# A change to a kernel

A Trainium2 kernel in Tile. Each change is traced through the code before it is run; then its result is given, and at the end why.

## The inputs

From the reference program:

~~~python
D_MODEL = 1024
BATCH = 1
SEQ = 256
DEPTH = 1
GRID_W = 64
CTX_LEN = 256
N_MOD = 6
NORM_EPS = 1e-6
MIX_WIDTH = D_MODEL
RET_HEADS = 4
RET_WIDTH = MIX_WIDTH // 2
RET_DV = RET_WIDTH // RET_HEADS
RET_DK = RET_DV // 2
RET_CHUNK = 128
DIFF_HEADS = 4
DIFF_WIDTH = MIX_WIDTH - RET_WIDTH
DIFF_DV = DIFF_WIDTH // DIFF_HEADS
DIFF_D = DIFF_DV // 2
Q_BLOCK = 128
ROPE_DIM = RET_DK
ROPE_BASE = 10000.0
RET_QK_COLS = RET_HEADS * RET_DK
IN_SPLITS = (RET_QK_COLS, 2 * RET_QK_COLS, 2 * RET_QK_COLS + RET_WIDTH, 2 * RET_QK_COLS + 2 * RET_WIDTH, 2 * RET_QK_COLS + 2 * RET_WIDTH + DIFF_WIDTH, 2 * RET_QK_COLS + 2 * RET_WIDTH + 2 * DIFF_WIDTH)
IN_COLS = 2 * RET_QK_COLS + 2 * RET_WIDTH + 3 * DIFF_WIDTH
PEER_HEADS = 8
PEER_NKEYS = 128
PEER_N_EXPERTS = PEER_NKEYS * PEER_NKEYS
PEER_QDIM = 256
PEER_HALF = PEER_QDIM // 2
PEER_TOPK = 16
PEER_BLOCK = 128
DEPTH_2 = 2
N_A = DEPTH_2 // 2
N_B = DEPTH_2 - N_A
CONV_W = 3
N_HEADS = 8
HEAD_DIM = D_MODEL // N_HEADS
def setup_inputs(seed=0):
    out = dict(first_inputs(seed))
    for name, value in second_inputs(seed + 1).items():
        if name != "x":
            out[name + "_2"] = value
    return out
def setup_inputs(seed=0):
    import zlib
    import numpy as np
    out = dict(_drawn_inputs(seed))
    spreads = {}
    factors = {'norm1_g': 5.726,
     'norm2_g': 8.0,
     'ret_norm_g': 8.0,
     'diff_qk_norm_g': 8.0,
     'diff_lambda': 4.098,
     'diff_norm_g': 8.0,
     'norm_mem_2': 8.0,
     'norm_memkv_2': 8.0,
     'norm_ffn_2': 3.593,
     'norm_final_2': 2.81,
     'kv_norm_2': 8.0}
    for name, (base, spread) in spreads.items():
        noise = np.random.default_rng([zlib.crc32(name.encode()), seed]).standard_normal(out[name].shape)
        drawn = base * np.exp(spread * noise) if base else spread * noise
        out[name] = __import__('jax').numpy.asarray(drawn.astype(out[name].dtype))
    for name, factor in factors.items():
        out[name] = (out[name] * factor).astype(out[name].dtype)
    return out
~~~

## The kernel

This version passes the check below. Parts that the changes do not touch are left out, as marked.

~~~python
from contextlib import ExitStack
import numpy as np
import concourse.bass as bass
import concourse.tile as tile
from concourse import mybir
F32 = mybir.dt.float32
F32R = mybir.dt.float32r
I32 = mybir.dt.int32
U32 = mybir.dt.uint32
AF = mybir.ActivationFunctionType
OP = mybir.AluOpType
AX = mybir.AxisListType
PSUM = bass.MemoryType.PSUM
DRAM = bass.MemoryType.DRAM
P = 128
T = 256
D = 1024
KC = 8
EPS = 1e-6
NCH = 128
NKC_FF = 22
LAM_INIT = 0.8 - 0.6
BANKS = {"mm": 3, "sc": 2, "aux": 2, "pair": 2, "fill": 1}
RATE = 1.5
DECAY = (2, 15, 10, 'h', ('g', 0))
SOON = 1
PLACE_K = 4
RAW2 = 3
MRAW = 4
# ... lines 30 to 40 stand in the diff
POS = 40
MEMK = 4
NORM1 = 0
BYP = 2
CADD = 'vector'
MIXLO = 'v'
RETLO = 'v'
AHEAD = 1
MID = 1
# ... lines 50 to 56 stand in the diff
    def __init__(self, ctx, tc, io):
        self.ctx, self.tc, self.nc, self.io = ctx, tc, tc.nc, io
        self.const = ctx.enter_context(tc.tile_pool(name="const", bufs=1))
        self.wpool = ctx.enter_context(tc.tile_pool(name="weights", bufs=2))
        self.psfill = ctx.enter_context(tc.tile_pool(name="psfill", bufs=1, space=PSUM))
        self.lo_turn = 0
        self.folding = []
        self.filler = self.steady = iter(())
        self.rate, self.due = RATE, 0
        self.adder = self.nc.gpsimd
        self.lo_plan = "v"
    def pool(self, ctx, name, bufs=1, **kw):
        return ctx.enter_context(self.tc.tile_pool(name=name, bufs=bufs, **kw))
    def banks(self, ctx, name):
        self.ps = ctx.enter_context(self.tc.tile_pool(name="psum" + name, bufs=2, space=PSUM))
    def psum(self, shape, tag="mm"):
        pool = self.psfill if tag == "fill" else self.ps
        return pool.tile(shape, F32, name=tag, tag=tag, bufs=BANKS[tag])
    def after(self, ins, other):
        self.tc.add_manual_dep(ins.ins, other.ins.name,
                               mybir.DependencyInfo(mybir.DependencyClass.NoSync, mybir.DependencyReason.DATA),
                               reason="order")
    def raw(self, src, pool=None, tag="raw", bufs=3):
        t = (pool or self.wpool).tile([P, 1024], F32, name=tag, tag=tag, bufs=bufs)
        self.nc.sync.dma_start(t, src)
        return t
    def split_w(self, raw, pool, pre, plan=None):
        nc = self.nc
        w = raw.shape[1]
        hi = pool.tile([P, w], F32R, name=pre + "hi", tag=pre + "hi", bufs=3)
        lo = pool.tile([P, w], F32R, name=pre + "lo", tag=pre + "lo", bufs=2 if pre == "w" else 3)
        self.hi_copy = nc.scalar.copy(hi, raw)
        if plan is None:
            plan = self.lo_plan[self.lo_turn % len(self.lo_plan)]
            self.lo_turn += 1
        (nc.vector if plan == "v" else nc.gpsimd).tensor_sub(lo, raw, hi)
        return hi, lo
    def weight(self, src, lo=None):
        if lo is None:
            self.due += self.rate
            while self.due >= 1:
                next(self.steady, None)
                self.due -= 1
        return self.split_w(self.raw(src), self.wpool, "w", lo)
    def mm3(self, out, pairs, first=True, last=True, late=False):
        nc = self.nc
        n = len(pairs)
        order = [(s, i) for s in range(3) for i in range(n)]
        if late:
            order.sort(key=lambda si: (si[1], si[0]))
        for j, (s, i) in enumerate(order):
            wh, wl, xh, xl = pairs[i]
            a, b = ((wh, xh), (wl, xh), (wh, xl))[s]
            self.matmul = nc.tensor.matmul(out, a, b, start=first and j == 0, stop=last and j == 3 * n - 1)
    def fill(self, n):
        for _ in range(n):
            next(self.filler, None)
    def at(self, place):
        self.fill(PLACES.get(place, 0))
        for _ in range(DECAY.count(place)):
            next(self.decaying)
    def block(self, out, src, x, cols=slice(None), lo=None, late=False, w=None):
        wh, wl = w or self.weight(src, lo)
        self.mm3(out, [(wh[:, k * P:(k + 1) * P], wl[:, k * P:(k + 1) * P],
                        x[0][:, k, cols], x[1][:, k, cols]) for k in range(KC)], late=late)
    def natural(self, tag, srcs, toks, done, lo=None):
        for _ in self.natural_steps(tag, srcs, toks, done, lo):
            pass
    def natural_steps(self, tag, srcs, toks, done, lo=None):
        nc = self.nc
        for n in range(len(srcs) // 2):
            outs = [self.psum([P, 2, T], tag) for _ in range(len(toks) // 2)]
            for q in range(2):
                wh, wl = self.weight(srcs[2 * n + q], lo)
                for i, (xh, xl) in enumerate(toks):
                    for kk in range(4):
                        k = 4 * q + kk
                        w = slice(kk * T, kk * T + T)
                        for s, (a, b) in enumerate(((xh, wh), (xl, wh), (xh, wl))):
                            self.matmul = nc.tensor.matmul(outs[i // 2][:, i % 2], a[:, k, :], b[:, w],
# ... lines 137 to 141 left out
                yield
# ... lines 143 to 177 left out
    def tracked_norm(self, pool, tag, bank="aux", urgent=False, last=None, **kw):
        last = not urgent if last is None else last
        s = self.psum([P, T], bank)
# ... lines 181 to 193 left out
    def modulated(self, pool, tags, x, r, A, Bv, h, cols):
        nc = self.nc
        for k in range(KC):
            t = pool.tile([P, T], F32, name="modt", tag=tags[k % len(tags)], bufs=2)
            nc.vector.scalar_tensor_tensor(t, x[:, k], A[:, k:k + 1], r, op0=OP.mult, op1=OP.mult)
# ... lines 199 to 215 left out
    def constants(self):
        nc, io, c = self.nc, self.io, self.const
        self.ident = c.tile([P, P], F32, name="ident")
        self.iota = c.tile([P, P], F32, name="iota")
# ... lines 220 to 228 left out
    def load_constants(self):
        nc, io = self.nc, self.io
        for t, name in ((self.ident, "ident"), (self.bmod, "b_mod"), (self.iota, "iota")):
# ... lines 232 to 240 left out
    def mod_group(self, pool, g):
# ... lines 242 to 259 left out
        def turn():
# ... lines 261 to 263 left out
            nc.vector.tensor_tensor(self.mod[:, 4 * g:4 * g + 4, :], tr,
                                    self.bmod[:, 4 * g:4 * g + 4, None].to_broadcast([P, 4, 2]), op=OP.add)
# ... lines 266 to 269 left out
    def mod_rest(self, pool, groups):
# ... lines 271 to 278 left out
        for g, half in ((g, half) for g in groups for half in range(2)):
            acc = pool.tile([P, 512], F32, name="macc", tag="macc", bufs=2)
            for k in range(KC):
# ... lines 282 to 290 left out
                yield
            c0 = 16 + 8 * g + 4 * half
            late.append((acc, slice(c0, c0 + 4)))
        for _ in range(4):
            yield
# ... lines 296 to 308 left out
    def decay(self, pool, M):
# ... lines 310 to 312 left out
        nc.sync.dma_start(d, io["decay"][None, :].to_broadcast([P, 8]))
# ... lines 314 to 332 left out
        yield
        for h in range(4):
# ... lines 335 to 343 left out
            yield
    def lam(self, pool, ls):
        nc, io = self.nc, self.io
        lp = self.load(pool, "lam", [P, 4, 64], src=io["lam"][None].to_broadcast([P, 4, 64]))
# ... lines 348 to 354 left out
    def mixer(self):
        nc, io, tc = self.nc, self.io, self.tc
        with ExitStack() as ctx:
# ... lines 358 to 364 left out
            with ExitStack() as c1:
                p1 = self.pool(c1, "mix1")
                ctxT = p1.tile([P, KC, T], F32, name="ctxT")
                self.filler = self.mem_ahead(fpool, p1)
# ... lines 369 to 371 left out
                self.mod_start(p1)
                self.at("s")
                self.lam(p1, ls)
                self.decaying = self.decay(p1, M)
                for g in range(4):
                    self.mod_group(p1, g)
# ... lines 378 to 384 left out
                r1 = self.norm(p1, self.x, "nr", bufs=2)
                r2 = self.norm(p1, ctxT, "nr", bufs=2)
# ... lines 387 to 389 left out
                bx = p1.tile([P, KC, 2], F32, name="bx")
                nc.vector.tensor_copy(bx, self.mod[:, 0:8, :])
                self.modulated(p1, ("modt",), self.x, r1, ax, bx[:, :, 0], h, X)
# ... lines 393 to 395 left out
                gates = [self.psum([P, 2, T]) for _ in range(2)]
# ... lines 397 to 400 left out
                self.modulated(p1, ("modt",), ctxT, r2, ac, bx[:, :, 1], h, C)
# ... lines 402 to 405 left out
                for _ in self.decaying:
# ... lines 407 to 440 left out
            def turned(z, kq):
                for (q, _), out in zip(z, kq):
                    self.rope_out(pool, q[:, :T], out[:, :T], cos, sin)
                return kq
            def weigh(hd, kq):
                dk, dq = kq
                es = []
                for tt in range(2):
                    e, rs = [], pool.tile([P, 6], F32, name="dsm", tag="dsm", bufs=3)
                    for p in range(2):
                        s = self.psum([P, 2 * T], "sc")
                        nc.tensor.matmul(s, dq[p * 64:p * 64 + 64, tt * P:(tt + 1) * P],
# ... lines 453 to 462 left out
            def apply(hd, es):
                aT = pool.tile([P, 4, 2, P], F32, name="aT", tag="aT", bufs=1)
                for tt, e in enumerate(es):
# ... lines 466 to 468 left out
                    nc.scalar.copy(aT[:, :, tt], tr)
# ... lines 470 to 492 left out
            rk = [pool.tile([P, 2 * T], F32, name="rk", tag="dk", bufs=2) for _ in range(2)]
            rq = [pool.tile([P, T], F32, name="rq", tag="dq", bufs=2) for _ in range(2)]
# ... lines 495 to 538 left out
            for _ in self.steady:
# ... lines 540 to 542 left out
            self.fill(20)
# ... lines 544 to 551 left out
                nc.vector.scalar_tensor_tensor(self.x[:, m], o, gate[:, m:m + 1], self.x[:, m],
                                               op0=OP.mult, op1=OP.add)
                self.track(self.x[:, m], m, ("hdy", "hna"))
                self.at(("o", m))
    def head_squared(self, pool, y):
        nc = self.nc
        ys = pool.tile([P, T], F32, name="hdy", tag="hdy", bufs=2)
        sq = pool.tile([P, T], F32, name="hna", tag="hna", bufs=2)
        nc.scalar.activation(sq, y, AF.Square)
        nc.vector.tensor_copy(ys, y)
        return ys, sq
    def head_norm(self, pool, y, g, out=None):
        nc = self.nc
        ys, sq = y
        s = self.psum([P, T], "aux")
        nc.tensor.matmul(s, self.ones, sq, start=True, stop=True)
        r = self.rstd(pool, s, P, "hn", a=sq, bufs=2)
        if out is None:
            out = ys
        nc.vector.scalar_tensor_tensor(out, ys, g, r, op0=OP.mult, op1=OP.mult)
        return out
    def squared(self, pool, o, n):
        nc = self.nc
        w = n * T
        q = pool.tile([P, w], F32, name=f"qkq{n}", tag=f"qkq{n}", bufs=2)
        sq = pool.tile([P, w], F32, name=f"qkr{n}a", tag=f"qkr{n}a", bufs=1)
        nc.scalar.copy(q, o)
        nc.scalar.activation(sq, q, AF.Square)
        return q, sq
    def qk_norm(self, pool, z, bd, g, out, n):
        nc = self.nc
        q, sq = z
        w = n * T
        s = self.psum([P, w], "aux")
        nc.tensor.matmul(s, bd, sq, start=True, stop=True)
        r = self.rstd(pool, s, 64, f"qkr{n}", (P, w), a=sq)
        if n == 2:
            nc.vector.scalar_tensor_tensor(out[:, T:], q[:, T:], g, r[:, T:], op0=OP.mult, op1=OP.mult)
        nc.vector.scalar_tensor_tensor(q[:, :T], q[:, :T], g, r[:, :T], op0=OP.mult, op1=OP.mult)
    def peer(self):
        nc, io = self.nc, self.io
        with ExitStack() as ctx:
            self.banks(ctx, "peer")
            big = self.pool(ctx, "slots")
            pool = self.pool(ctx, "peer")
            slots = big.tile([P, NCH, T], F32, name="slots")
            h = (pool.tile([P, KC, T], F32R, name="h2h"), pool.tile([P, KC, T], F32R, name="h2l"))
            space = slots[:, FREE:, :].rearrange("p c t -> p (c t)")
            at = [0]
            def take(n):
                a = space[:, at[0]:at[0] + n]
                at[0] += n
                assert at[0] <= (NCH - FREE) * T
                return a
            gctx = ExitStack()
            gpool = self.pool(gctx, "gates")
            a2 = self.scale_of(4, G_NORM2, 0, 2)
            self.modulated(gpool, ("gel", "glo"), self.x, self.r0, a2, self.mod[:, 24:32, 0], h, slice(None))
            keys = take(2048).rearrange("p (a n) -> p a n", a=16)
            nc.sync.dma_start(keys, io["keys"])
            sel = [take(3 * P).rearrange("p (a n) -> p a n", a=3) for _ in range(2)]
            selT = gpool.tile([P, 2, T], F32, name="selT")
            gate_hi, gate_ratio = gpool.tile([P, T], F32, name="gatehi"), self.r0
            qs = [take(T) for _ in range(4)]
            S = [take(4 * P).rearrange("p (a n) -> p a n", a=4) for _ in range(8)]
            def query(j):
                o = self.psum([P, T])
                self.block(o, io["w_query"][j], h)
                q = qs[j % 4]
                nc.scalar.copy(q, o)
                return q
            sps = []
            def scores(j, q):
                if j % 4 == 0:
                    sps[:] = [self.psum([P, 2, 4, P], "pair")]
                for tt in range(2):
                    nc.tensor.matmul(sps[0][:, tt, j % 4], q[:, tt * P:(tt + 1) * P], keys[:, j],
                                     start=True, stop=True)
                if j % 4 == 3:
                    for tt in range(2):
# ... lines 632 to 643 stand in the diff
                z = sets[tt]
                Sx = S[2 * hp + tt]
                v = z["v"].rearrange("p (a n) -> p a n", a=4)
                iu = z["iu"].rearrange("p (a n) -> p a n", a=4)
                w = z["w"].rearrange("p (a n) -> p a n", a=4)
                for i in range(4):
                    nc.vector.max(v[:, i, 0:8], Sx[:, i])
                    nc.vector.max_index(iu[:, i, 0:8], v[:, i, 0:8], Sx[:, i])
                    nc.vector.match_replace(w[:, i], v[:, i, 0:8], Sx[:, i], LOWEST)
# ... lines 653 to 668 stand in the diff
                    nc.vector.max_index(pu[:, i, 0:8], best[:, i, 0:8], cf[:, i])
                    nc.vector.match_replace(w2[:, i], best[:, i, 0:8], cf[:, i], LOWEST)
# ... lines 671 to 684 stand in the diff
                    nc.vector.tensor_tensor(one, one, ii[:, :, side, None, :].to_broadcast([P, 2, 16, 16]),
                                            op=OP.mult)
# ... lines 687 to 694 stand in the diff
                    e = sel[tt][:, 2].rearrange("p (h n) -> p h n", h=8)
                    top = b[:, :, 0:1].to_broadcast([P, 8, 16])
                    nc.vector.tensor_tensor(e, b, top, op=OP.subtract)
                    ex = nc.scalar.activation(e, e, AF.Exp)
                    self.after(ex, behind)
                    behind = ex
                for tt in range(2):
                    st = stats[tt]
                    e = sel[tt][:, 2].rearrange("p (h n) -> p h n", h=8)
                    nc.vector.tensor_reduce(st[:, 0:8], e, axis=AX.X, op=OP.add)
                    nc.vector.reciprocal(st[:, 8:16], st[:, 0:8])
                    nc.vector.tensor_tensor(e, e, st[:, 8:16, None].to_broadcast([P, 8, 16]), op=OP.mult)
            def turn():
                for tt in range(2):
                    cols = slice(tt * P, (tt + 1) * P)
                    tr = self.psum([P, 3, P], "pair")
                    for i in range(3):
                        nc.tensor.transpose(tr[:, i], sel[tt][:, i], self.ident)
                    nc.scalar.copy(selT[:, :, cols], tr[:, 0:2])
                    hi, ratio = gate_hi[:, cols], gate_ratio[:, cols]
                    nc.scalar.copy(hi.bitcast(F32R), tr[:, 2])
                    low, inv = stats[tt][:, 0:P], stats[tt][:, P:]
                    nc.vector.tensor_sub(low, tr[:, 2], hi)
                    nc.vector.tensor_scalar(inv, hi, 1e-36, None, op0=OP.max)
                    nc.vector.reciprocal(inv, inv)
                    nc.vector.tensor_mul(ratio, low, inv)
            def routing():
# ... lines 722 to 727 stand in the diff
                q = ahead
# ... lines 729 to 744 stand in the diff
                    yield A, Bt
            def group(g, done):
                ts = slice(g * TG, g * TG + TG)
                o = self.psum([P, TG, 2, P], "pair")
                for j in range(2):
                    while len(ready) < AHEAD and (part := next(parts, None)):
                        ready.append(part)
                    A, Bt = ready.pop(0)
                    for i in range(2):
                        nc.tensor.matmul(o[:, 2 * j + i], A[:, i], Bt[:, i], start=True, stop=True)
                lo = gpool.tile([P, TG, P], F32, name="glo", tag="glo", bufs=2)
                nc.scalar.copy(lo, o[:, :, 1])
                if done:
                    nc.vector.tensor_add(lo[:, :, :done], o[:, :, 0, :done], lo[:, :, :done])
                    sl = slots[:, :done, ts].rearrange("p c t -> p t c")
                    getattr(nc, GMUL).tensor_mul(sl, lo[:, :, :done], sl)
# ... lines 761 to 771 stand in the diff
                if half >= 2 * R1 - 1:
                    want = min(NG, -(-NG * (half - 2 * R1 + 2) // (NCH - 2 - 2 * R1)))
                    while gdone < want:
                        group(gdone, done)
                        gdone += 1
            for cp in range(NCH // 2):
                self.lo_plan = UPLAN if cp < R1 else GPLAN
                o = self.psum([P, 2, T])
                for i in range(2):
                    self.block(o[:, i], io["peer_u"][2 * cp + i], h)
                    if i == 0 and MID:
                        groups(2 * cp - 1, 2 * cp)
                if cp == NCH // 2 - 1:
                    first = self.weight(io["peer_v"][0])
                tau = gdone * TG
                sl = slots[:, 2 * cp:2 * cp + 2, :]
                if tau < T:
                    gelu = nc.scalar.activation(sl[:, :, tau:], o[:, :, tau:], AF.Gelu)
# ... lines 790 to 796 stand in the diff
                if cp == RT:
                    turn()
                groups(2 * cp, 2 * cp + 2)
            self.lo_plan = "v"
            gctx.close()
            pool = self.pool(ctx, "experts")
            acc = [self.psum([P, 2, 512], "pair") for _ in range(2)]
            if "mod_dbg" not in io:
                self.steady, self.rate = self.mod_rest(pool, (3,)), 1
            def chunk(c):
                w = self.weight(io["peer_v"][c]) if c else first
                a = pool.tile([P, T], F32R, name="acth", tag="acth", bufs=2)
                b = pool.tile([P, T], F32R, name="actl", tag="actl", bufs=2)
                nc.scalar.copy(a, slots[:, c])
                nc.vector.tensor_sub(b, slots[:, c], a)
                return a, b, w
            def product(c, th, a, b, w):
                tsl = slice(th * P, th * P + P)
                for s, (x, wt) in enumerate(((a, w[0]), (b, w[0]), (a, w[1]))):
                    for dh in range(2):
                        nc.tensor.matmul(acc[th][:, dh], x[:, tsl], wt[:, dh * 512:dh * 512 + 512],
                                         start=c == 0 and s == 0, stop=c == NCH - 1 and s == 2)
            def collect(th):
                tsl = slice(th * P, th * P + P)
                for q in range(4):
                    e = nc.scalar.copy if th or q % 2 else nc.vector.tensor_copy
                    e(ot[:, th, q * T:(q + 1) * T], acc[th][:, q // 2, q % 2 * T:q % 2 * T + T])
                for q in range(2):
                    tr = self.psum([P, 4, P])
                    for i in range(4):
                        k = 4 * q + i
                        nc.tensor.transpose(tr[:, i], ot[:, th, k * P:(k + 1) * P], self.ident)
                    for i in range(4):
                        k = 4 * q + i
                        nc.vector.scalar_tensor_tensor(self.x[:, k, tsl], tr[:, i], gate[:, k:k + 1],
                                                       self.x[:, k, tsl], op0=OP.mult, op1=OP.add)
            gate = self.mod[:, 40:48, 0]
            ot = slots[:, 0:8, :].rearrange("p (a c) t -> p a (c t)", a=2)
            for c in range(NCH - 2):
                if c == POS:
                    self.positions(pool)
                parts = chunk(c)
                for th in range(2):
                    product(c, th, *parts)
            for _ in self.steady:
                pass
            ends = [(c, chunk(c)) for c in (NCH - 2, NCH - 1)]
            for c, parts in ends:
                product(c, 0, *parts)
            product(ends[0][0], 1, *ends[0][1])
            collect(0)
            product(ends[1][0], 1, *ends[1][1])
            collect(1)
    def mem_kv(self, pool, mpool, l, key, value, norm=None):
        nc, io = self.nc, self.io
        if l == 0:
            first = self.weight(io["mem_wk"][0, 0], "v")
        hm = [pool.tile([P, KC, T], F32R, name="hm" + c, tag="hm" + c, bufs=1) for c in "hl"]
        m = mpool.tile([P, KC, T], F32, name="memx", tag="memx", bufs=1)
        for k in range(0, KC, MEMK):
            nc.sync.dma_start(m[:, k:k + MEMK], io["memT"][:, k:k + MEMK])
        for k in range(KC):
            self.gain_chunk(m[:, k], G_MEMKV + l, k, hm[0][:, k], hm[1][:, k])
        if norm is None:
            acc = pool.tile([P, T], F32, name="mracc", tag="mracc", bufs=1)
            nc.vector.tensor_mul(acc, m[:, 0], m[:, 0])
            for k in range(1, KC):
                sq = pool.tile([P, T], F32, name="mrsq", tag="mrsq", bufs=2)
                nc.vector.tensor_mul(sq, m[:, k], m[:, k])
                nc.vector.tensor_add(acc, acc, sq)
        else:
            r, rn = norm()
        yield
        for m2 in range(4):
            o = self.psum([P, 2, T], "fill")
            for i in range(2):
                self.block(o[:, i], io["mem_wk"][l, 2 * m2 + i], hm, lo=FILL_LO, late=m2 == i == 0,
                           w=first if l == m2 == i == 0 else None)
                if norm is None and m2 == 0 and i == 0:
                    s = self.psum([P, T], "aux")
# ... lines 877 to 883 left out
                yield
        toks = [(hm[0][:, :, i * P:(i + 1) * P], hm[1][:, :, i * P:(i + 1) * P]) for i in range(2)]
        yield from self.natural_steps("fill", [io["mem_wv"][l, q] for q in range(8)], toks,
# ... lines 887 to 898 left out
    def key_out(self, out, o, r):
        self.nc.vector.tensor_mul(out, o, r[:, None, :].to_broadcast([P, 2, T]))
# ... lines 901 to 903 left out
    def mem_ahead(self, pool, mpool):
# ... lines 905 to 916 left out
        yield from self.mem_kv(pool, mpool, 0, put(0, self.key_out), put(1, self.value_out))
# ... lines 918 to 964 left out
    def mem_attn(self, l, kv):
        nc, io = self.nc, self.io
        with ExitStack() as ctx:
# ... lines 968 to 972 left out
            def query(hd):
# ... lines 974 to 981 left out
                nc.vector.scalar_tensor_tensor(q, o, 1.0 / 16.0, r[:, None, :].to_broadcast([P, 2, T]),
# ... lines 983 to 986 left out
            def weigh(hd, q):
                ps = []
                for tt in range(2):
                    s = self.psum([P, T], "sc")
                    t = slice(tt * P, (tt + 1) * P)
# ... lines 992 to 995 left out
            def turned(ps):
                pT = [pool.tile([P, 2, 2, P], F32R, name="pT" + c, tag="pT" + c, bufs=2) for c in "hl"]
                for tt, p in enumerate(ps):
# ... lines 999 to 1001 left out
                    nc.scalar.copy(pT[0][:, :, tt], tr)
                    nc.vector.tensor_sub(pT[1][:, :, tt], tr, pT[0][:, :, tt])
# ... lines 1004 to 1023 left out
            def rest():
                pT = turned(ps)
                yield
                apply(3, pT)
            self.residual_l(io["mem_wo"][l], cat, 6, rest())
    def residual_l(self, blocks, act, ready=0, rest=None):
# ... lines 1030 to 1034 left out
        if rest is not None:
            for m in range(EARLY):
                if m == EARLY - 1:
                    next(rest)
                begun.append((self.psum([P, T]), self.weight(blocks[m])))
                part(m, *begun[m], range(ready))
            next(rest, None)
# ... lines 1042 to 1050 left out
    def conv_mixer(self, hook):
        nc, io = self.nc, self.io
        with ExitStack() as ctx:
# ... lines 1054 to 1057 left out
            def gate(m, o, b):
                cu = pool.tile([P, 2, T], F32, name="cu", tag="cu", bufs=2)
                nc.vector.tensor_mul(cu, o, r[:, None, :].to_broadcast([P, 2, T]))
# ... lines 1061 to 1096 left out
    def swiglu(self, l):
        nc, io = self.nc, self.io
        with ExitStack() as ctx:
# ... lines 1100 to 1103 left out
            for m in range(NKC_FF):
# ... lines 1105 to 1110 left out
                nc.vector.tensor_mul(gu, o, r[:, None, :].to_broadcast([P, 2, T]))
# ... lines 1112 to 1133 left out
    def positions(self, pool):
# ... lines 1135 to 1137 left out
        nc.sync.dma_start(pi, io["positions"].to_broadcast([R, T]))
# ... lines 1139 to 1161 left out
    def moba(self):
        nc, io = self.nc, self.io
        with ExitStack() as ctx:
# ... lines 1165 to 1209 left out
            def weigh(hd, q):
                ps = []
                for tt in range(2):
                    w = (tt + 1) * P
                    s = self.psum([P, T], "sc")
                    nc.tensor.matmul(s[:, :w], q[:, tt * P:(tt + 1) * P], kT[:, hd, :w], start=True, stop=True)
                    sm = pool.tile([P, T], F32, name="msk", tag="msk", bufs=2)
                    nc.vector.tensor_add(sm[:, :w], s[:, :w], mask[:, tt, :w])
                    ps.append(self.softmax(pool, sm[:, :w], w, "bs"))
                return ps
            def pturned(ps):
                pT = pool.tile([P, 3, P], F32, name="pT", tag="pT", bufs=2)
                tr = self.psum([P, 3, P], "aux")
                for tt, p in enumerate(ps):
                    for j in range(tt + 1):
                        nc.tensor.transpose(tr[:, 2 * j + tt - j], p[:, j * P:(j + 1) * P], self.ident)
# ... lines 1226 to 1249 left out
            def rest():
                pT = pturned(ps)
                yield
# ... lines 1253 to 1267 left out
def build(tc, io, parts=("mixer", "peer", "second")):
    nc = tc.nc
    with ExitStack() as ctx:
# ... lines 1271 to 1280 left out
        else:
            nc.sync.dma_start(b.x, io["xT"])
            with ExitStack() as c0:
                b.banks(c0, "x")
                b.sums = b.pool(c0, "ahead")
                if "second" in parts:
                    b.filler = b.mem_ahead(b.sums, b.sums)
                    b.fill(20)
# ... lines 1289 to 1298 left out
        if "second" in parts:
            with ExitStack() as c2:
# ... lines 1301 to 1303 left out
                side = b.pool(c2, "side")
                kv1, b.filler = b.mem_fill(kvp, side, 1)
# ... lines 1306 to 1312 left out
                b.fill(20)
# ... lines 1314 to 1332 left out
def shape_constants():
    f = np.float32
    c = {"ident": np.eye(P, dtype=f), "iota": np.broadcast_to(np.arange(P, dtype=f), (P, P))}
# ... lines 1336 to 1400 left out
~~~

## The check

Each version is built for the chip and then run in the instruction-level simulator with its race detector on. The run must end, and the outputs must be finite and agree with the reference within bounds. A version can fail by a data race, a semaphore race, a deadlock, NaN or inf, wrong values, a read of memory that it has not written, or a refusal by the build. The simulator fills memory that was never written with NaN and refuses most reads of bytes that still belong to an earlier tile. Tile gives a tile its slot at its first write; tiles of one tag take their slots in the order in which the code first writes them, while other ready work may be reordered; a deadlock over slots is found when the kernel is built. The race detector takes semaphore waits and drains, with what follows from them, as order. Queue order serves between TensorE's matmuls and transposes, except in the row-tile case below; on another engine it does not order a compute instruction's write after an earlier compute instruction's read, whatever the distance. It also counts as data races, when nothing orders them, two engines on one PSUM bank and 32-partition quadrant, reads included; two matmuls from different row tiles of one tiling mode into one bank and quadrant; and two Pool instructions in which different Q7 cores both read or both write the same 16 partitions, the cores being counted from each operand's start partition. A wait on an engine's compute instruction covers its earlier compute instructions. Most reads of SBUF or PSUM bytes last written under another tensor's name are refused, padding included.

## Change 1, to the kernel above

~~~diff
--- before.py
+++ after.py
@@ -30,11 +30,12 @@
 PLACES = {0: 1, 3: 1, 5: 2, 6: 1, 10: 1, 12: 1, 's': 2, 'h': 4, 'g': 10, 'n': 1, ('g', 0): 1, 'v': 4, ('d', 1): 1, ('o', 0): 3, ('o', 2): 1, ('o', 3): 1, ('o', 4): 1, ('o', 5): 4, ('o', 7): 10, ('c', 1): 1, ('c', 3): 1, ('c', 5): 1, 'ce': 1, 'm0': 1, 'mq0': 1, 'me0': 1, 'f0': 1, 'b': 2, 'bk': 1, 'bq': 1, ('mh0', 2): 1, ('bh', 0): 1, ('bh', 5): 1, ('bh', 7): 1}
 FILL_LO = 'p'
 FREE = 48
-QPLAN = ["v", "p", "p", "p"]
+QPLAN = ["p", "p", "p", "p"]
 UPLAN = "p"
 GMUL = "gpsimd"
-GPLAN = "v"
+GPLAN = "vp"
 HOT = 3
+QSTEPS, USTEPS = 2, 4
 HOOK = 1
 EARLY = 1
 QLO = 'vector'
@@ -50,7 +51,7 @@
 DE = 2, 2
 GATELO = 'v'
 ROPER = 1
-ROUTE = 13, 14, 15, 16
+ROUTE = 18, 19, 20
 LOWEST = -3.0e38
 G_NORM1, G_NORM2, G_MIX, G_MEM, G_MEMKV, G_FFN, G_KV, G_FINAL = 0, 1, 2, 4, 6, 8, 10, 11
 class Build:
@@ -632,12 +633,14 @@
                         nc.scalar.copy(S[j // 4 * 2 + tt], sps[0][:, tt])
             def small(n, dt=F32):
                 return take(n) if dt == F32 else take(n).bitcast(dt)
+            bank = self.psum([P, 512], "fill")
+            iota = bank[:, 0:P]
+            nc.vector.tensor_copy(iota, self.iota)
             sets = []
             for _ in range(2):
                 sets.append(dict(
-                    v=small(64), iu=small(64, U32), i=small(64), w=small(512), w2=small(512),
-                    cand=small(512), best=small(32), pu=small(32, U32), hu=small(32, U32), lu=small(32, U32),
-                    p1=small(32), p2=small(32), one=small(512)))
+                    v=small(64), iu=small(64, U32), w=small(512), w2=small(512),
+                    cand=small(512), pu=small(32, U32), pp=small(64, U32), one=small(512)))
             score = [small(128).rearrange("p (h n) -> p h n", h=8) for _ in range(2)]
             stats = [small(2 * P) for _ in range(2)]
             def route(hp, tt):
@@ -653,16 +656,19 @@
                     nc.vector.max(v[:, i, 8:16], w[:, i])
                     nc.vector.max_index(iu[:, i, 8:16], v[:, i, 8:16], w[:, i])
                     yield
-                nc.vector.tensor_copy(z["i"], z["iu"])
-                ii = z["i"].rearrange("p (h s n) -> p h s n", h=2, s=2)
+                mine = bank[:, P + 192 * tt:P + 192 * tt + 160]
+                nc.vector.tensor_copy(mine[:, 0:64], z["iu"])
+                ii = mine[:, 0:64].rearrange("p (h s n) -> p h s n", h=2, s=2)
                 vv = z["v"].rearrange("p (h s n) -> p h s n", h=2, s=2)
+                v0 = mine[:, 64:96].rearrange("p (h n) -> p h n", h=2)
+                nc.vector.tensor_copy(v0, vv[:, :, 0])
                 cand = z["cand"].rearrange("p (h a b) -> p h a b", h=2, a=16)
-                nc.vector.tensor_tensor(cand, vv[:, :, 0, :, None].to_broadcast([P, 2, 16, 16]),
+                nc.vector.tensor_tensor(cand, v0[:, :, :, None].to_broadcast([P, 2, 16, 16]),
                                         vv[:, :, 1, None, :].to_broadcast([P, 2, 16, 16]), op=OP.add)
                 yield
                 cf = z["cand"].rearrange("p (h n) -> p h n", h=2)
                 w2 = z["w2"].rearrange("p (h n) -> p h n", h=2)
-                best = z["best"].rearrange("p (h n) -> p h n", h=2)
+                best = score[tt][:, hp * 2:hp * 2 + 2]
                 pu = z["pu"].rearrange("p (h n) -> p h n", h=2)
                 for i in range(2):
                     nc.vector.max(best[:, i, 0:8], cf[:, i])
@@ -671,14 +677,13 @@
                     nc.vector.max(best[:, i, 8:16], w2[:, i])
                     nc.vector.max_index(pu[:, i, 8:16], best[:, i, 8:16], w2[:, i])
                     yield
-                nc.vector.tensor_scalar(z["hu"], z["pu"], 4, None, op0=OP.logical_shift_right)
-                nc.vector.tensor_scalar(z["lu"], z["pu"], 15, None, op0=OP.bitwise_and)
-                nc.vector.tensor_copy(z["p1"], z["hu"])
-                nc.vector.tensor_copy(z["p2"], z["lu"])
+                nc.vector.tensor_scalar(z["pp"][:, 0:32], z["pu"], 4, None, op0=OP.logical_shift_right)
+                nc.vector.tensor_scalar(z["pp"][:, 32:64], z["pu"], 15, None, op0=OP.bitwise_and)
+                nc.vector.tensor_copy(mine[:, 96:160], z["pp"])
                 yield
                 one = z["one"].rearrange("p (h k n) -> p h k n", h=2, k=16)
-                for side, pp in ((0, z["p1"]), (1, z["p2"])):
-                    pb = pp.rearrange("p (h k) -> p h k", h=2)
+                for side in range(2):
+                    pb = mine[:, 96 + 32 * side:128 + 32 * side].rearrange("p (h k) -> p h k", h=2)
                     nc.vector.tensor_tensor(one, pb[:, :, :, None].to_broadcast([P, 2, 16, 16]),
                                             self.iota[:, None, None, 0:16].to_broadcast([P, 2, 16, 16]),
                                             op=OP.is_equal)
@@ -687,8 +692,6 @@
                     nc.vector.tensor_reduce(sel[tt][:, side, hp * 32:hp * 32 + 32],
                                             z["one"].rearrange("p (k n) -> p k n", n=16), axis=AX.X, op=OP.add)
                     yield
-                nc.vector.tensor_copy(score[tt][:, hp * 2:hp * 2 + 2], best)
-                yield
             def gates(behind):
                 for tt in range(2):
                     b = score[tt]
@@ -722,6 +725,7 @@
                 for hp in range(4):
                     for tt in range(2):
                         yield from route(hp, tt)
+            todo = routing()
             ahead = query(0)
             for j in range(16):
                 self.lo_plan = QPLAN[j // 4]
@@ -729,16 +733,21 @@
                 if j < 15:
                     ahead = query(j + 1)
                 scores(j, q)
+                if j > 3:
+                    for _ in range(QSTEPS):
+                        next(todo)
             TG = 4
             NG = T // TG
             def hot(g):
                 for j in range(2):
                     A = gpool.tile([P, 2, P], F32R, name="ohA", tag="ohA", bufs=HOT)
                     Bt = gpool.tile([P, 2, 2, P], F32R, name="ohB", tag="ohB", bufs=HOT)
+                    t = g * TG + 2 * j
+                    nc.vector.tensor_tensor(A, iota[:, None, :].to_broadcast([P, 2, P]),
+                                            selT[:, 1, t:t + 2, None].to_broadcast([P, 2, P]), op=OP.is_equal)
                     for i in range(2):
                         t = g * TG + 2 * j + i
-                        nc.gpsimd.tensor_scalar(A[:, i], self.iota, selT[:, 1, t:t + 1], None, op0=OP.is_equal)
-                        nc.vector.tensor_scalar(Bt[:, i, 0], self.iota, selT[:, 0, t:t + 1], gate_hi[:, t:t + 1],
+                        nc.vector.tensor_scalar(Bt[:, i, 0], iota, selT[:, 0, t:t + 1], gate_hi[:, t:t + 1],
                                                 op0=OP.is_equal, op1=OP.mult)
                         nc.scalar.activation(Bt[:, i, 1], Bt[:, i, 0].bitcast(F32), AF.Copy,
                                              scale=gate_ratio[:, t:t + 1])
@@ -761,11 +770,9 @@
                 if done < NCH:
                     nc.vector.tensor_add(slots[:, done:, ts].rearrange("p c t -> p t c"), o[:, :, 0, done:],
                                          lo[:, :, done:])
-            R0, RG, RT, R1 = ROUTE
-            todo = routing()
+            RG, RT, R1 = ROUTE
             parts = (part for g in range(NG) for part in hot(g))
             ready = []
-            steps = 8 * 11
             gdone = 0
             def groups(half, done):
                 nonlocal gdone
@@ -790,7 +797,7 @@
                 if tau:
                     nc.scalar.activation(o[:, :, :tau], o[:, :, :tau], AF.Gelu)
                     nc.vector.tensor_mul(sl[:, :, :tau], o[:, :, :tau], sl[:, :, :tau])
-                for _ in range(-(-steps // R0)):
+                for _ in range(USTEPS):
                     next(todo, None)
                 if cp == RG:
                     gates(gelu)
~~~

### Trace

1. The diff, hunk by hunk.
 - Constants: `QPLAN` all "p"; `GPLAN` "vp"; new `QSTEPS, USTEPS = 2, 4`; `ROUTE` goes from four numbers to `18, 19, 20`.
 - `bank = self.psum([P, 512], "fill")`, with `iota = bank[:, 0:P]` copied from `self.iota`. The sets lose `i`, `best`, `hu`, `lu`, `p1`, `p2` and gain `pp` (64, U32).
 - `route`: `mine`, 160 columns of `bank` per `tt`, holds the float indices, `v0` and the two position halves. `best` becomes a view of `score[tt]`.
 - The shift and mask go to `pp`, and one copy goes to `mine[:, 96:160]`. The copy to `score` and its yield go.
 - `todo = routing()` moves ahead of the queries, with `QSTEPS` steps per query for `j > 3`.
 - `hot`: both halves of `A` come from one Vector `tensor_tensor` instead of two Pool instructions. `Bt` reads the PSUM `iota`.
 - The unpack becomes `RG, RT, R1 = ROUTE`; `steps` and `R0` go; each `cp` takes `USTEPS` steps.

2. PSUM space. `BANKS["fill"]` is 1 and its pool `psfill` is opened in `__init__`, so its bank was already reserved. In `peer`, "mm" takes 3 banks, "pair" is [P,2,4,P], which is 4096 bytes or 2 banks, twice, so 4, and "fill" takes 1. That is 8. 512 fp32 is exactly 2048 bytes, the size of the `[P, 2, T]` fill tiles elsewhere. It fits.

3. Can `bank` wait for ever on its slot? The tag has one buffer, and `natural_steps` yields inside `for q`, so its `outs` can stay open between filler steps. The printed yields of `mem_kv` are 1, then 4, then 4 times 2 from `natural_steps`, 13 in all. The mixer has 20 steps over the `("o", m)` places and calls `self.fill(20)` after them; without the mixer, `b.fill(20)` is printed. The body of `mem_ahead` around `mem_kv` is left out, but 20 steps drain the printed part, so no fill tile stays half done.

4. Does anything ask for "fill" while `bank` lives? It is last read in `hot`. In `peer`, `block` reaches `weight`, which steps `self.steady`; the mixer ran `for _ in self.steady:` to its end. `mod_rest((3,))` is set only after the `cp` loop, when `bank` has had its last read. No filler call stands in `peer`. No slot cycle is found.

5. Bank sharing. The Trainium skill's PSUM page says any two engines on one bank and quadrant collide, reads included. Accesses to `bank`: `tensor_copy(iota, self.iota)`, the copies into `mine`, the `cand` add, the `is_equal` and multiply on `one`, `A` and `Bt[:, i, 0]`. All are `nc.vector`. The ScalarE instruction in `hot` reads `Bt` and `gate_ratio`, both SBUF. The instruction that used `self.iota` on Pool is gone, which matters because GpSimd cannot read PSUM. No second engine touches the bank.

6. Operand legality. The same page allows a Vector instruction only one tensor input from PSUM, the second being read as zeros. `cand`: `v0` PSUM, `vv` SBUF. First `one`: `pb` PSUM, `self.iota` SBUF; here the old SBUF table is kept, which is what keeps the rule. Multiply: `one` SBUF, `ii` PSUM. `A`: `iota` PSUM, `selT` SBUF. `Bt`: `iota` PSUM, pointer scalars in SBUF. Every write to PSUM is F32, four bytes, so the narrow-write rule is met. Everything starts at partition 0.

7. Columns of `bank`. `iota` is 0:128. For tt=0, `mine` is 128:288; for tt=1, 320:480. Inside: 0:64 indices, 64:96 `v0` (2×16), 96:128 high halves, 128:160 low halves. Nothing overlaps and 480 ≤ 512. Each part is written in the same `route` call before it is read: `mine[:, 96:160]` before the side loop, `v0` before `cand`. `iota` is written before any group. The gaps 288:320 and 480:512 are never read.

8. `pp` is U32: the shift fills 0:32 and the mask 32:64, both from the 32-wide `pu`. One copy converts 64 integers of at most 15, exact in fp32. Side 0 takes 96:128 and side 1 takes 128:160, matching the old `p1` and `p2`.

9. `best` in `score`. `score[tt]` is [P,8,16], and rows `hp*2:hp*2+2` give [P,2,16]. `max` writes 0:8 and 8:16 of each; the index and replace instructions read the same view. Later `hp` values use other rows. `gates` first reads `score` at `cp == RG`. All eight rows are filled if routing is over by then.

10. Count of steps. Yields per route: 4 in the first loop, 1 after `cand`, 2 in the second loop, 1 after the positions, 2 for the sides, so 10. The old 11 included the removed copy. Eight routes give 80. Queries j=4..15 give 24, so the bare `next(todo)` never meets the end. The `cp` loop owes 56, which is 14 trips, cp=0..13. `gates` at 18 follows.

11. Are the scores there for the early routes? `S[j // 4 * 2 + tt]` is written at j%4==3. Steps 1 to 20 use `S[0]` and `S[1]`, written at j=3; the first step is at j=4, after `scores(4)`. Step 21 starts route(1,0), at j=14, reading `S[2]` from j=7. During the `cp` loop all eight exist.

12. Is routing data overwritten in `slots`? `space` starts at chunk 48. Sums: keys 2048, sel 768, qs 1024, S 4096, sets 2×2272=4544, score 256, stats 512, total 13248 of 20480. Chunk writes reach 48 at cp=24. The group writes to `slots[:, done:, ts]` can hit it sooner: the first group runs at half 39, in the middle of cp=20, with done=40. `turn()` at cp=19 is the last reader of `sel` and `stats`. Program order is right, and Tile adds the waits.

13. Group schedule. Half 39: want = ceil(64·1/86) = 1. Then cp=20 has tau=4, so its columns 0:4 multiply the routed weights just put in chunks 40 and 41. A middle half, 80: ceil(64·42/86)=32. Half 124: 64, so at cp=63 tau=256 and only the multiply branch runs. `gelu` is bound at cp=18, since tau is 0 there. All chunks below 40 were written over all columns before group 0.

14. `A`. For t = g·4+2j, `A[:, i]` compares `iota` with `selT[:, 1, t+i]`, the same values as the old loop. Last trip: g=63, j=1, t=254, slice 254:256, inside T. The inner `t` is reassigned only afterwards. The output is F32R as before, and the matmul reads `A[:, i]` with an F32R `Bt`. `ohA` keeps its shape and three buffers; with `AHEAD = 1` at most one pair waits.

15. Plans. `GPLAN[lo_turn % 2]` alternates, and "p" gives a Pool `tensor_sub` of SBUF tiles, the form `UPLAN` uses. `QPLAN[j // 4]` still has four entries. `R0` and `steps` have no remaining printed reader.

16. Weighing. The riskiest new access is the Vector read of the PSUM `iota`, in the single-buffer "fill" bank, in `hot`. It closes on `nc.vector.tensor_copy(iota, self.iota)` ahead of it, with only Vector in the bank and `selT` in SBUF as the other input. The second risk is an unfinished filler holding the bank, closed by `self.fill(20)` as far as printed. Routing ends at cp=13, before `gates` at 18. No fault is found, so a pass is expected.

Verdict before the run: it passes the check (chance of passing: 87 in 100).

### Result

The version passed the check. It also gave the right result on a Trainium2 chip.

## Why change 1 passed

A near version read memory that it had not written, or went out of bounds:

~~~text
RuntimeError: Attempt to read data for sbuf tensor selT_3180 (id: 497) accessed memory that's potentially conflicting with
  - hdy_2697 (line 559, 
~~~

From that version to this one:

~~~diff
--- before.py
+++ after.py
@@ -52,5 +52,5 @@
 GATELO = 'v'
 ROPER = 1
-ROUTE = 18, 20, 20
+ROUTE = 18, 19, 20
 LOWEST = -3.0e38
 G_NORM1, G_NORM2, G_MIX, G_MEM, G_MEMKV, G_FFN, G_KV, G_FINAL = 0, 1, 2, 4, 6, 8, 10, 11
~~~

The tightest point is the order between `turn()`, which fills `selT` and `gate_hi`, and the first group, whose `hot` reads them. `R1` is 20, so `if half >= 2 * R1 - 1` opens at half 39. With `MID = 1`, `groups(2 * cp - 1, 2 * cp)` is called with 39 inside trip cp=20, between the two blocks. There `want` is ceil(64·1/86) = 1 and group 0 runs.

`if cp == RT: turn()` stands later in the same loop body. `ROUTE = 18, 19, 20` makes `RT` 19, so `turn()` is written one trip earlier. The call after it in that trip has half 38 and issues no group.

The near version's `ROUTE = 18, 20, 20` put `turn()` after the middle call of cp=20. Group 0 then read `selT` before any write, and the message reports just that: a read of `selT_3180` on bytes that conflict with the older `hdy_2697`. The rule, from the check and the message, is that most reads of bytes still belonging to an earlier tile are refused.

The rest of the chain holds too: 80 routing steps (24 in the queries, 56 over cp=0..13) end before `gates` at 18 and `turn` at 19. The kernel before the change, with `RT` 15 and `R1` 16, had the same one-trip margin.

The trace in hindsight. The forecast was right. The deciding facts are in step 12: "the first group runs at half 39, in the middle of cp=20", with `turn()` at cp=19. The trace used them only for `turn()` as "the last reader of `sel` and `stats`"; it never asked who writes `selT` before `hot` reads it, and step 16 named the PSUM `iota` as the riskiest access instead. The main risk was thus closed by its numbers, not by its argument.

The sums recount correctly. Steps 3 and 4 rested partly on left-out bodies of `mem_ahead` and the mixer; the pass settles that the single "fill" bank did not deadlock the build. The separate chip result shows right output there.

To carry over. When the trip numbers in a staged schedule such as `ROUTE` change, find the first trip and the place inside its body where the consumer (`hot`) can run, mid-body calls included, and check that the producer (`turn()`) is written earlier; equal trip numbers were not enough here.
